# A change to a kernel

A Trainium2 kernel in Tile for eight cores. Each change is traced through the code before it is run; then its result is given, and at the end why.

## The inputs

From the reference program:

~~~python
D_MODEL = 2048
BATCH = 1
SEQ = 256
DEPTH = 1
D_FF = 5632
POOL_WINDOWS = (2, 4, 8, 16)
POOL_GROUPS = 4
POOL_GROUP_DIM = 256
POOL_WIDTH = POOL_GROUPS * POOL_GROUP_DIM
N_HEADS = 16
N_KV_GROUPS = 4
HEADS_PER_GROUP = N_HEADS // N_KV_GROUPS
HEAD_DIM = 128
Q_WIDTH = N_HEADS * HEAD_DIM
KV_WIDTH = N_KV_GROUPS * HEAD_DIM
CMP_BLOCK = 32
CMP_STRIDE = 16
CMP_HIDDEN = 256
SEL_BLOCK = 64
SEL_TOPK = 16
WINDOW = 512
NSA_Q_BLOCK = 64
N_NSA_BRANCHES = 3
FORCE_BONUS = 1000.0
IN_WIDTH = POOL_WIDTH + Q_WIDTH + 6 * KV_WIDTH + N_NSA_BRANCHES * N_HEADS + 2 * D_MODEL
RMS_EPS = 1e-6
kernel_name = 'hybrid_pool_nsa_macaron_block'
_drawn_inputs = setup_float32
def setup_float32(seed: int = 0) -> dict:
    key = jax.random.key(0)
    k = jax.random.split(key, 23)
    L = DEPTH
    f32 = jnp.float32
    def w(kk, shape, fan_in):
        return jax.random.normal(kk, shape, f32) * (fan_in ** -0.5)
    def gain(kk, shape):
        return 1.0 + 0.02 * jax.random.normal(kk, shape, f32)
    return {
        'x': jax.random.normal(k[0], (BATCH, SEQ, D_MODEL), f32),
        'ffn1_norm': gain(k[1], (L, D_MODEL)),
        'ffn1_w_gate': w(k[2], (L, D_MODEL, D_FF), D_MODEL),
        'ffn1_w_up': w(k[3], (L, D_MODEL, D_FF), D_MODEL),
        'ffn1_w_down': w(k[4], (L, D_FF, D_MODEL), D_FF),
        'mix_norm': gain(k[5], (L, D_MODEL)),
        'w_in': w(k[6], (L, D_MODEL, IN_WIDTH), D_MODEL),
        'pool_w': w(k[7], (L, POOL_GROUPS, POOL_GROUP_DIM, POOL_GROUP_DIM), POOL_GROUP_DIM),
        'pool_scale': gain(k[8], (L, POOL_WIDTH)),
        'cmp_pe_k': 0.1 * jax.random.normal(k[9], (L, CMP_BLOCK, HEAD_DIM), f32),
        'cmp_pe_v': 0.1 * jax.random.normal(k[10], (L, CMP_BLOCK, HEAD_DIM), f32),
        'cmp_k_w1': w(k[11], (L, CMP_BLOCK * HEAD_DIM, CMP_HIDDEN), CMP_BLOCK * HEAD_DIM),
        'cmp_k_w2': w(k[12], (L, CMP_HIDDEN, HEAD_DIM), CMP_HIDDEN),
        'cmp_v_w1': w(k[13], (L, CMP_BLOCK * HEAD_DIM, CMP_HIDDEN), CMP_BLOCK * HEAD_DIM),
        'cmp_v_w2': w(k[14], (L, CMP_HIDDEN, HEAD_DIM), CMP_HIDDEN),
        'w_pool_up': w(k[15], (L, POOL_WIDTH, D_MODEL), POOL_WIDTH),
        'w_nsa_up': w(k[16], (L, Q_WIDTH, D_MODEL), Q_WIDTH),
        'w_out': w(k[17], (L, D_MODEL, D_MODEL), D_MODEL),
        'ffn2_norm': gain(k[18], (L, D_MODEL)),
        'ffn2_w_gate': w(k[19], (L, D_MODEL, D_FF), D_MODEL),
        'ffn2_w_up': w(k[20], (L, D_MODEL, D_FF), D_MODEL),
        'ffn2_w_down': w(k[21], (L, D_FF, D_MODEL), D_FF),
        'final_norm': gain(k[22], (D_MODEL,)),
    }
def setup_float32(seed=0):
    import zlib
    import numpy as np
    out = dict(_drawn_inputs(seed))
    spreads = {}
    factors = {'ffn1_norm': 6.281,
     'mix_norm': 5.638,
     'pool_scale': 20.992,
     'cmp_pe_k': 111.962,
     'cmp_pe_v': 109.109,
     'ffn2_norm': 24.939,
     'final_norm': 22.712}
    for name, (base, spread) in spreads.items():
        noise = np.random.default_rng([zlib.crc32(name.encode()), seed]).standard_normal(out[name].shape)
        drawn = base * np.exp(spread * noise) if base else spread * noise
        out[name] = __import__('jax').numpy.asarray(drawn.astype(out[name].dtype))
    for name, factor in factors.items():
        out[name] = (out[name] * factor).astype(out[name].dtype)
    return out
def setup_inputs():
    return {k: jnp.asarray(v).astype(jnp.bfloat16) for k, v in setup_float32(0).items()}
~~~

## The kernel

This version passes the check below. Parts that the changes do not touch are left out, as marked.

~~~python
import ml_dtypes
import numpy as np
from concourse import bass, mybir
from concourse.replica_groups import get_cc_xor_peer_info
BF = mybir.dt.bfloat16
F32 = mybir.dt.float32
ALU = mybir.AluOpType
AF = mybir.ActivationFunctionType
AX = mybir.AxisListType
ET = mybir.EngineType
D = 2048
KT = 16
FF = 704
NEG = -1e30
SCALE = 128 ** -0.5
EPS = 1e-6
WINS = (2, 4, 8, 16)
def input_shard_spec():
    r = ("core_a", "core_b", "hbm")
    return {
        "ffn1_w_gate": (None, None, r),
        "ffn1_w_up": (None, None, r),
# ... lines 23 to 41 left out
    ident = np.eye(128, dtype=np.float32)
# ... lines 43 to 58 left out
def kernel(tc, ins, outs):
    nc = tc.nc
    V, S, P, T = nc.vector, nc.scalar, nc.gpsimd, nc.tensor
# ... lines 62 to 68 left out
    with contextlib.ExitStack() as st:
# ... lines 70 to 72 left out
        pq = st.enter_context(tc.psum_pool(name="pq", bufs=2))
        st.enter_context(tc.manual_schedule())
        def sb(shape, dt, name, tag=None):
            return sp.tile(shape, dt, name=name, tag=tag or name)
        def bank(name, dt=F32):
            return pp.tile([128, 512 if dt == F32 else 1024], dt, name=name, tag="ps")
        def small(name, dt=F32):
            return pq.tile([128, 512 if dt == F32 else 1024], dt, name=name, tag="sm")
        def mm(o, l, r, start, stop):
            return T.matmul(o, l, r, start=start, stop=stop, skip_group_check=True)
        H = (0, 1)
        bufA = [sb([128, 8, 384], BF, f"bufA_{h}") for h in H]
        bufB = [sb([128, 8, 258], BF, f"bufB_{h}") for h in H]
        kvr = [sb([128, 6, 128], BF, f"kvr_{h}") for h in H]
        ppr = [sb([128, 8, 32], F32, f"ppr_{h}") for h in H]
        kcr = [sb([128, 2, 2, 64], BF, f"kcr_{h}") for h in H]
        def view(t, n):
            v = t[:].rearrange("p r f -> p (r f)")[:, :8 * n]
            return v.rearrange("p (r f) -> p r f", r=8)
        rs1 = [view(t, 256) for t in bufA]
        hr1 = [view(t, 258) for t in bufB]
        brc = [view(t, 384) for t in bufA]
        bufC = sb([128, 8, 256], BF, "bufC")
        mrc = [view(bufB[0], 256), view(bufC, 256)]
        hr2 = [view(t, 258) for t in bufA]
        rs2 = [view(t, 256) for t in bufB]
        frc0 = view(bufA[0], 260)
        frc1 = [view(bufA[1], 192), view(bufC, 70)]
        shared = [t[:] for g in (bufA, bufB, kvr, ppr, kcr, [bufC]) for t in g]
        loads = []
        def after(i, j):
            tc.add_manual_dep(
                i.ins, j.ins.name,
                mybir.DependencyInfo(mybir.DependencyClass.Sync, mybir.DependencyReason.DATA),
                reason="load order",
            )
        named = {}
        def load(dst, src, label=None):
            i = nc.sync.dma_start(out=dst, in_=src)
            if label:
                named[label] = i
            size = 1
            for n in dst.shape:
                size *= n
            cost = max(size * 2 / 330e3, 0.36)
            room, j = 5.0 - cost, len(loads)
            while j and loads[j - 1][1] <= room:
                j -= 1
                room -= loads[j][1]
            if j:
                after(i, loads[j - 1][0])
            loads.append((i, cost))
            return i
        const = sb([128, 417], BF, "const")
        xt = sb([128, 2, D], BF, "xt")
        g1r = sb([128, 128], BF, "g1r")
# ... lines 129 to 131 left out
        xv = ins["x"][0].rearrange("(h p) d -> p h d", p=128)
        def load_x(c):
            load(xt[:, :, 512 * c:512 * c + 512], xv[:, :, 512 * c:512 * c + 512])
        def load_gu(wg, wu, nm, tags, between=None):
            tiles = []
            for c in range(4):
                t = wp.tile([128, 4, 2 * FF], BF, name=f"{nm}_{c}", tag=tags[c])
                for a in range(2):
                    if between and (c, a) != (3, 1):
                        between(2 * c + a)
                    r = slice(512 * c + 256 * a, 512 * c + 256 * a + 256)
                    if between and c + a == 0:
                        for k in range(2):
                            load(t[:, k, :FF], wg[0, 128 * k:128 * k + 128, :])
                            load(t[:, k, FF:], wu[0, 128 * k:128 * k + 128, :])
                        continue
                    load(t[:, 2 * a:2 * a + 2, :FF], wg[0, r, :].rearrange("(k p) n -> p k n", p=128), f"{nm}{4 * c + 2 * a}")
                    load(t[:, 2 * a:2 * a + 2, FF:], wu[0, r, :].rearrange("(k p) n -> p k n", p=128), f"{nm}{4 * c + 2 * a + 1}")
                tiles.append(t)
            return tiles
        wdl = wp.tile([128, D], BF, name="wdl", tag="wdl")
        def load_down(wd, nm, tags):
            tiles = []
            for c in range(3):
                t = wp.tile([128, 2 if c < 2 else 1, D], BF, name=f"{nm}_{c}", tag=tags[c])
                for a in range(2):
                    r = 256 * c + 128 * a
                    n = 128 if r < 640 else 64
                    v = t[:, a] if r < 640 else wdl[:]
                    load(v[:n, :1024], wd[0, r:r + n, :1024], f"{nm}{4 * c + 2 * a}")
                    load(v[:n, 1024:], wd[0, r:r + n, 1024:], f"{nm}{4 * c + 2 * a + 1}")
                    tiles.append(v)
            return tiles
        gu1 = load_gu(ins["ffn1_w_gate"], ins["ffn1_w_up"], "gu1", ["ga", "gb", "gc", "gd"], lambda i: load_x({0: 0, 2: 1, 3: 2, 5: 3}[i]) if i in (0, 2, 3, 5) else None)
        xs = sb([128, 2, 256], BF, "xs", tag="kvs_0")
        wd1 = load_down(ins["ffn1_w_down"], "wd1", ["wd_0", "wd_1", "wd_2"])
        gm = sb([128, 2], BF, "gm")
        g2 = sb([128, 2], BF, "g2")
        psc = sb([128, 1], BF, "psc")
        gfin = sb([128, 256], BF, "gfin")
# ... lines 172 to 174 left out
        w1 = wp.tile([128, KT, 512], BF, name="w1", tag="w1")
        wtm = wp.tile([128, KT, 304], BF, name="wtm", tag="wtm")
        w2 = [wp.tile([128, KT, 256], BF, name=f"w2_{i}", tag=("ga", "gb")[i]) for i in range(2)]
        win = ins["w_in"][0]
        def load_in(dst, c0, off, n, kk, label=None):
            src = win[1024 * kk:1024 * kk + 1024, bass.ds(off, n)] if not isinstance(off, int) else \
                win[1024 * kk:1024 * kk + 1024, off:off + n]
            load(dst[:, 8 * kk:8 * kk + 8, c0:c0 + n], src.rearrange("(k p) n -> p k n", p=128), label)
# ... lines 183 to 189 left out
        cw1 = wp.tile([128, 2, 4, 256], BF, name="cw1", tag="cw1")
        cw2 = wp.tile([128, 2, 2, 128], BF, name="cw2", tag="cw2")
        pw = wp.tile([128, 2, 128], BF, name="pw", tag="pw")
        wpu = wp.tile([128, 8, 256], BF, name="wpu", tag="wd_2")
        wnu = wp.tile([128, KT, 256], BF, name="wnu", tag="wd_0")
        wo = wp.tile([128, KT, 256], BF, name="wo", tag="wd_1")
        def load_w2(i):
            for k in H:
                load_in(w2[i], 0, 6192 + 2048 * i + 256 * pid, 256, k, f"w2{i}{k}")
        def load_quarter(t, nm, a):
            load(t[:, 4 * a:4 * a + 4], ins[nm][0, 512 * a:512 * a + 512].rearrange("(k p) n -> p k n", p=128), f"{nm}{a}")
# ... lines 201 to 207 left out
        for i, nm in enumerate(("k", "v")):
            load(cw2[:, i], ins[f"cmp_{nm}_w2"][0].rearrange("(k p) n -> p k n", p=128), f"cw2{i}")
        load(pw[:], ins["pool_w"][0, 0].rearrange("(k p) n -> p k n", p=128))
        load_w2(1)
        for a in range(2):
            load(wpu[:, 4 * a:4 * a + 4], ins["w_pool_up"][0, 512 * a:512 * a + 512].rearrange("(k p) n -> p k n", p=128), f"wpu{a}")
        for a in range(4):
            load_quarter(wnu, "w_nsa_up", a)
        for a in range(4):
            load_quarter(wo, "w_out", a)
        gu2 = load_gu(ins["ffn2_w_gate"], ins["ffn2_w_up"], "gu2", ["w1", "gc", "gd", "ga"])
        ident = const[:, 0:128]
        maskb = const[:, 128:384]
        maska = const[:, 256:384]
        maskc = (const[:, 384:400], const[:, 400:416])
        mean = const[:, 416:417]
        zz = sb([128, 512], BF, "zz", tag="pr")
        V.memset(zz[:], 0.0)
        wps = small("wps")
        for _ in range(6):
            mm(wps[:], zz[:, :128], zz[:], True, True)
        identf = sb([128, 128], F32, "identf")
        V.tensor_copy(out=identf[:], in_=ident)
        onesf = sb([128, 128], F32, "onesf")
        V.memset(onesf[:], 1.0)
        mhalf = sb([128, 1], F32, "mhalf")
        V.memset(mhalf[:], -0.5)
        def tofloat(src, n, name):
            t = sb([128, n], F32, name)
            V.tensor_copy(out=t[:], in_=src)
            return t
# ... lines 239 to 241 left out
        cc = st.enter_context(
            tc.collective(replica_groups=[list(range(8))], shared_outs=shared, sems=24)
        )
        sems = iter(cc.sems)
        unread, sent = [], []
        def done_sem():
            if not unread:
                unread.append(next(sems))
            return unread[0]
        def bcast(dst, src, **kw):
            s = next(sems)
            done = done_sem()
            inc = cc.remote_dma_broadcast_einops(dst.bitcast(F32), src.bitcast(F32), remote_sem=s, local_sem=done, **kw)
            cc.wait_inc(s, inc, acquire=[dst])
            unread.append(src)
        def sources_read():
            done, srcs = unread[0], unread[1:]
            inc = P.remote_dma_broadcast_local_sem_inc * len(srcs) + 16 * (len(sent) // 2)
            srcs += sent
            sent.clear()
            cc.wait_inc(done, inc, acquire_for_writing=srcs, block_collective=True)
            unread.clear()
        mark = sb([128, 128], BF, "mark")
        def release(label):
            after(named[label], P.memset(mark[:], 0.0))
        def allgather(dst, src):
            bcast(dst, src, repeat="R p f -> S p R f")
        def alltoall(dst, src):
            bcast(dst, src, rearrange="R p S f -> S p R f")
        def quad_exchange(h):
# ... lines 272 to 274 left out
            for arm in tc.SwitchCoreId([ET.Pool], n=128):
# ... lines 276 to 296 left out
                cc.remote_dma_fused(out_, local_sem=done)
            cc.wait_inc(s, 16, acquire=[dst[:], kcr[h][:]])
            sent.append(src[:])
            sent.append(kvp[h][:])
        def rms_cols(ssq, name):
            b = sb([128, 1], F32, name + "_b")
            P.tensor_tensor(out=b[:], in0=ssq, in1=mhalf[:], op=ALU.pow)
            return b
        def rms_bcast(rstd, dst, name):
            dg = sb([128, 128], F32, name + "_dg")
            V.tensor_scalar(out=dg[:], in0=identf[:], scalar1=rstd[:, 0:1], scalar2=None, op0=ALU.mult)
            ps = small(name + "_ps")
            T.matmul(ps[:, :128], onesf[:], dg[:], start=True, stop=True)
            V.tensor_copy(out=dst, in_=ps[:, :128])
        def bc(ap, n, w):
            return ap.unsqueeze(1).to_broadcast([128, n, w])
        def joint(tiles, nm):
            t = wp.tile([128, KT, 128], BF, name=nm, tag="joint")
            def part(k0, n, eng):
                eng(
                    out=t[:, k0:k0 + n, :].rearrange("p k (a c) -> p k a c", a=2),
                    in_=tiles[k0 // 4][:, k0 % 4:k0 % 4 + n].rearrange("p k (a c) -> p k a c", a=2)[:, :, :, 640:704],
                )
            return t, part
        def wcol(tiles, k, i):
            kind, j = i
            if kind == "x":
                return j[:, k, :]
            t = tiles[k // 4][:, k % 4, :]
            if kind == "g":
                return t[:, 128 * j:128 * j + 128]
            return t[:, FF + 128 * j:FF + 128 * j + 128]
# ... lines 329 to 335 left out
        V.memset(warm[:], 0.0)
        S.activation(out=warm[:], in_=warm[:], func=AF.Silu)
        g1f = sb([128, KT], F32, "g1f")
        agrp = nc.scalar.partition_id() // 2
        small_loads = [
            (gm[:], ins["mix_norm"][0].rearrange("(k p) -> p k", p=128)),
            (g2[:], ins["ffn2_norm"][0].rearrange("(k p) -> p k", p=128)),
            (psc[:], ins["pool_scale"][0].rearrange("(k p) -> p k", p=128)),
            (gfin[:], ins["final_norm"][:].partition_broadcast(128)),
            (pek[:4, 0, :], ins["cmp_pe_k"][0]),
            (pek[:4, 1, :], ins["cmp_pe_v"][0]),
            (pmat[:], pool_d[bass.ds(agrp, 1)].rearrange("a p f -> p (a f)")),
        ]
        def xchunk(c):
            if c == 0:
                gps = small("g1p")
                T.matmul(gps[:, :KT], g1r[:], ident[:, :KT], start=True, stop=True)
                V.tensor_copy(out=g1f[:], in_=gps[:, :KT])
            ps = small(f"xtp{c}", BF)
            for j in range(4):
                k = 4 * c + j
                for h in H:
                    T.transpose(ps[:, 256 * j + 128 * h:256 * j + 128 * h + 128], xt[:, h, 128 * k:128 * k + 128], ident)
            for j in range(4):
                k = 4 * c + j
                if j % 2 == 0:
                    V.tensor_scalar(out=xT[:, k, :], in0=ps[:, 256 * j:256 * j + 256], scalar1=g1f[:, k:k + 1], scalar2=None, op0=ALU.mult)
                else:
                    S.activation(out=xT[:, k, :], in_=ps[:, 256 * j:256 * j + 256], func=AF.Copy, scale=g1f[:, k:k + 1])
            if c < 3:
                xsquare(c + 1)
        def xsquare(c):
            for h in H:
                S.activation(out=junk[:], in_=xt[:, h, 512 * c:512 * c + 512], func=AF.Square, scale=D ** -0.5, accum_out=ssx[:, h, c:c + 1])
        order1 = [0, 1, 2, 3, 4, 5]
        banks = {i: bank(f"f1_{i}") for i in order1}
        def f1mm(i, k):
            b = banks[i]
            if i < 5:
                mm(b[:, :256], wcol(gu1, k, ("g", i)), xT[:, k, :], k == 0, k == KT - 1)
                mm(b[:, 256:], wcol(gu1, k, ("u", i)), xT[:, k, :], False, k == KT - 1)
            else:
                mm(b[:, :256], wcol(gu1, k, ("x", jt1)), xT[:, k, :], k == 0, k == KT - 1)
        gsi = {}
        def f1scale(i):
# ... lines 381 to 386 left out
            else:
                V.tensor_tensor(out=gs[:64, 0, :], in0=banks[i][:64, :256], in1=rbc1[:64], op=ALU.mult)
                S.activation(out=si[:64], in_=gs[:64, 0, :], func=AF.Silu)
                V.tensor_tensor(out=gs[:64, 1, :], in0=banks[i][64:128, :256], in1=rbc1[64:128], op=ALU.mult)
        def f1prod(i):
            gs, si = gsi[i]
            n = 128 if i < 5 else 64
            V.tensor_tensor(out=hid1[:n, i, :], in0=gs[:n, 1, :], in1=si[:n], op=ALU.mult)
# ... lines 395 to 397 left out
        for c in range(3):
            for a in range(2):
                jpart1(4 * c + 2 * a, 2, P.tensor_copy)
                for k in range(4 * c + 2 * a, 4 * c + 2 * a + 2):
                    for i in order1:
                        f1mm(i, k)
                    if k == (2 if c == 0 else 4 * c + 1):
                        xchunk(c + 1)
                for _ in range(1 + (c + a == 0)):
                    o, i = small_loads.pop(0)
                    nc.scalar.dma_start(out=o, in_=i)
        ssq = sb([128, 2], F32, "ssq")
        V.tensor_reduce(out=ssq[:], in_=ssx[:], axis=AX.X, op=ALU.add)
        rbc1 = sb([128, 256], F32, "rbc1", tag="pps_0")
        rxa = sb([128, 2], F32, "rxa")
        V.tensor_scalar(out=rxa[:], in0=ssq[:], scalar1=EPS, scalar2=None, op0=ALU.add)
        rx = sb([128, 2], F32, "rx")
        P.tensor_tensor(out=rx[:], in0=rxa[:], in1=mhalf[:].to_broadcast([128, 2]), op=ALU.pow)
        for a in range(2):
            jpart1(12 + 2 * a, 2, P.tensor_copy)
        P.tensor_scalar(out=halfi[:], in0=ident, scalar1=0.5, scalar2=None, op0=ALU.mult)
        rxd = sb([128, 256], F32, "rxd", tag="sum_b")
        for h in H:
# ... lines 421 to 434 left out
        V.tensor_copy(out=xs[:], in_=xt[:, :, bass.ds(256 * vpid, 256)])
        gmf = tofloat(gm[:], 2, "gmf")
        g2f = tofloat(g2[:], 2, "g2f")
        pscf = tofloat(psc[:], 1, "pscf")
        yp1 = sb([128, 2, KT, 128], BF, "yp1", tag="xT")
        def d1mm(ps, j, m, k, h, first, last):
            mm(ps[:, 128 * j:128 * j + 128], wd1[k][:, 128 * m:128 * m + 128], hid1[:, k, 128 * h:128 * h + 128], first, last)
        def d1evict(h, b, ps, eng):
            eng(out=yp1[:, h, 4 * b:4 * b + 4, :].rearrange("p a b -> p (a b)"), in_=ps[:])
# ... lines 444 to 475 left out
        def send1(h):
            alltoall(rs1[h], yp1[:, h].rearrange("p (s m) f -> p s (m f)", s=8))
        def sum8(src, name):
            a = sb([128, 4, 256], BF, name + "_a", tag="sum_a")
            V.tensor_tensor(out=a[:], in0=src[:, 0:4, :], in1=src[:, 4:8, :], op=ALU.add)
            b = sb([128, 2, 256], F32, name + "_b", tag="sum_b")
            V.tensor_tensor(out=b[:], in0=a[:, 0:2, :], in1=a[:, 2:4, :], op=ALU.add)
            c = sb([128, 256], F32, name + "_c", tag="sum_c")
            V.tensor_tensor(out=c[:], in0=b[:, 0, :], in1=b[:, 1, :], op=ALU.add)
            return c
        def share_a(hT, gf, name):
            pay = sb([128, 258], BF, name + "_pay")
            sq = sb([128, 2, 128], BF, name + "_sq")
            S.activation(out=sq[:], in_=hT[:], func=AF.Square)
            for m in range(2):
                V.tensor_scalar(out=pay[:, 128 * m:128 * m + 128], in0=hT[:, m, :], scalar1=gf[:, m:m + 1], scalar2=None, op0=ALU.mult)
            return pay, sq
        def share_b(ps_, dst, name):
            pay, sq = ps_
            ps = small(name + "_ss")
            for m in range(2):
                mm(ps[:, 0:1], sq[:, m, :], mean, m == 0, m == 1)
            V.tensor_scalar(out=pay[:, 256:258].bitcast(F32), in0=ps[:, 0:1], scalar1=EPS / 8, scalar2=None, op0=ALU.add)
            allgather(dst, pay[:])
        h1T = [sb([128, 2, 128], F32, f"h1T_{h}") for h in H]
        h2T = [sb([128, 2, 128], F32, f"h2T_{h}") for h in H]
        def resid1(h):
            c = sum8(rs1[h], f"s1_{h}")
            V.scalar_tensor_tensor(out=h1T[h][:], in0=c[:].rearrange("p (a b) -> p a b", a=2), scalar=0.5, in1=xrT[:, :, 128 * h:128 * h + 128], op0=ALU.mult, op1=ALU.add)
            return share_a(h1T[h], gmf, f"sh1_{h}")
        def resid1_pe(h):
            ps = small(f"s1_{h}")
            o = ps[:, :256]
            for r in range(8):
                mm(o, halfi[:], rs1[h][:, r, :], r == 0, False)
            mm(o.rearrange("p (a b) -> p a b", a=2), ident, xrT[:, :, 128 * h:128 * h + 128], False, True)
            v = o.rearrange("p (a b) -> p a b", a=2)
            r = share_a(v, gmf, f"sh1_{h}")
            S.copy(out=h1T[h][:], in_=v)
            return r
        def norm_a(src, name):
            q = sb([128, 1], F32, name + "_q")
            V.tensor_reduce(out=q[:], in_=src.bitcast(F32)[:, :, 128:129].rearrange("p r o -> p o r"), axis=AX.X, op=ALU.add)
            rt = rms_cols(q[:], name)
            dg = sb([128, 128], F32, name + "_dg")
            V.tensor_scalar(out=dg[:], in0=identf[:], scalar1=rt[:, 0:1], scalar2=None, op0=ALU.mult)
            return rt, dg
        def norm_b(ra, name):
            rt, dg = ra
            rb = sb([128, 128], F32, name + "_bc")
            ps = small(name + "_ps")
            T.matmul(ps[:, :128], onesf[:], dg[:], start=True, stop=True)
            S.copy(out=rb[:], in_=ps[:, :128])
            return rt, rb
        def kslice(t, k):
            return t[:, k // 2, 128 * (k % 2):128 * (k % 2) + 128]
# ... lines 532 to 535 left out
        def resid_x():
            psx = small("xrp", BF)
            for m in range(2):
                for h in H:
                    T.transpose(psx[:, 256 * m + 128 * h:256 * m + 128 * h + 128], xs[:, h, 128 * m:128 * m + 128], ident)
            V.tensor_copy(out=xrT[:].rearrange("p a b -> p (a b)"), in_=psx[:, :512])
# ... lines 542 to 545 left out
        S.activation(out=warm[:], in_=warm[:], func=AF.Exp)
# ... lines 547 to 551 left out
        tg = [sb([128, 512], BF, f"tg_{h}") for h in H]
        pj1bank = {}
        def pj1(h, ms=(2, 3, 0, 1)):
            if ms[0] == 2:
                pj1bank[h] = bank(f"pj1_{h}")
            ps = pj1bank[h]
            for m in ms:
                for k in range(KT):
                    mm(ps[:, 128 * m:128 * m + 128], w1[:, k, 128 * m:128 * m + 128], kslice(hr1[h], k), k == 0, k == KT - 1)
            return ps
        def pj1_out(h, ps):
            rt, rb = nrm1[h]
            p3 = ps[:].rearrange("p (a b) -> p a b", a=4)
            V.tensor_tensor(out=kvs[h][:, 0:256].rearrange("p (a b) -> p a b", a=2), in0=p3[:, 2:4], in1=bc(rb[:], 2, 128), op=ALU.mult)
        def pj1_kvp(h, ps):
            rt, rb = nrm1[h]
            p3 = ps[:].rearrange("p (a b) -> p a b", a=4)
            for g in range(2):
                V.tensor_tensor(
                    out=kvp[h][:, :, 32 * g:32 * g + 32].rearrange("p k (c q) -> p k c q", q=4),
                    in0=p3[:, 2 + g].rearrange("p (c k q) -> p k c q", c=8, k=4),
                    in1=rb[:].rearrange("p (c k q) -> p k c q", c=8, k=4), op=ALU.mult)
        def pj1_q(h, ps):
            rt, rb = nrm1[h]
            p3 = ps[:].rearrange("p (a b) -> p a b", a=4)
            V.tensor_tensor(out=qT[h][:], in0=p3[:, 0:2], in1=bc(rb[:], 2, 128), op=ALU.mult)
        pjtbank = {}
        def pjt_mm(h, k0, k1):
            if k0 == 0:
                pjtbank[h] = bank(f"pjt_{h}")
            for k in range(k0, k1):
                mm(pjtbank[h][:, :304], kslice(hr1[h], k), wtm[:, k, :], k == 0, k == KT - 1)
        def pjt_out(h):
            rt, rb = nrm1[h]
            ps2 = pjtbank[h]
            S.activation(out=kvs[h][:, 256:512], in_=ps2[:, 0:256], func=AF.Copy, scale=rt[:, 0:1])
            quad_exchange(h)
        def gates(h):
            rt, rb = nrm1[h]
            ps2 = pjtbank[h]
            rh = sb([128, 1], F32, f"rth_{h}")
            V.tensor_scalar(out=rh[:], in0=rt[:], scalar1=0.5, scalar2=None, op0=ALU.mult)
            gt = sb([128, 48], F32, f"gt_{h}")
            S.activation(out=gt[:], in_=ps2[:, 256:304], func=AF.Tanh, scale=rh[:, 0:1])
            V.tensor_scalar(out=gsel[h][:], in0=gt[:].rearrange("p (b n) -> p b n", b=3)[:, :, bass.ds(2 * vpid, 2)], scalar1=0.5, scalar2=0.5, op0=ALU.mult, op1=ALU.add)
        pj2bank = {}
        def pj2(h, m, k0=0, k1=KT):
            a = m // 2
            if m % 2 == 0 and k0 == 0:
                pj2bank[h, a] = bank(f"pj2_{h}{a}")
            ps = pj2bank[h, a]
            for k in range(k0, k1):
                mm(ps[:, 128 * (m % 2):128 * (m % 2) + 128], w2[a][:, k, 128 * (m % 2):128 * (m % 2) + 128], kslice(hr1[h], k), k == 0, k == KT - 1)
        def pj2_out(h, a):
            rt, rb = nrm1[h]
            gl = sb([128, 2, 128], F32, f"gl_{h}{a}", tag=f"gs1_{a}")
            V.tensor_tensor(out=gl[:], in0=pj2bank[h, a][:, :256].rearrange("p (a b) -> p a b", a=2), in1=bc(rb[:], 2, 128), op=ALU.mult)
            S.activation(out=tg[h][:, 256 * a:256 * a + 256], in_=gl[:].rearrange("p a b -> p (a b)"), func=AF.Tanh, scale=0.5)
        att = [{}, {}]
        HX = sb([128, 4, 16], F32, "HX")
        HB = sb([128, 4, 128], BF, "HB")
        P.memset(HB[:], 0.0)
        pcs = [sb([128, 2, 128], BF, f"pc_{h}") for h in H]
        for h in H:
            P.memset(pcs[h][:], 0.0)
        bpay = [sb([128, 384], BF, f"bpay_{h}") for h in H]
        def cmp1(h):
            cmp1_x(h)
            cmp1_mm(h)
        def cmp1_x(h):
            cx = att[h]["cx"] = sb([128, 2, 32, 4], BF, f"cx_{h}", tag="cx")
            for i in range(2):
                V.tensor_tensor(out=cx[:, i], in0=kcr[h][:, i].rearrange("p a (c q) -> p (a c) q", q=4), in1=bc(peT[:, i, :], 32, 4), op=ALU.add)
        def cmp1_mm(h):
            cx = att[h]["cx"]
            ps = small(f"cp_{h}")
            for i in range(2):
                for m in range(2):
                    o = ps[:, 32 * (2 * i + m):32 * (2 * i + m) + 32]
                    for q in range(4):
                        mm(o, cw1[:, i, q, 128 * m:128 * m + 128], cx[:, i, :, q], q == 0, q == 3)
            pps = sb([128, 4, 2, 32], F32, f"pps_{h}")
            src = ps[:, :128].rearrange("p (b g c) -> p g b c", b=4, g=4)
            V.tensor_copy(out=pps[:, :, 0, :].rearrange("p g (b c) -> p g b c", b=4), in_=src)
            S.copy(out=pps[:, :, 1, :].rearrange("p g (b c) -> p g b c", b=4), in_=src)
            alltoall(ppr[h][:], pps[:].rearrange("p g s f -> p (g s) f"))
        hsum = [sb([128, 2, 32], F32, f"hsum_{h}") for h in H]
        def poolmix(h):
            ps = small(f"pm_{h}")
            for j in range(2):
                o = ps[:, 128 * j:128 * j + 128]
                if h == 0:
                    mm(o, kvr[0][:, 4 + j], pmat[:, 0:128], True, True)
                else:
                    mm(o, kvr[0][:, 4 + j], pmat[:, 128:256], True, False)
                    mm(o, kvr[1][:, 4 + j], pmat[:, 256:384], False, True)
            pl = sb([128, 2, 128], BF, f"pl_{h}")
            S.copy(out=pl[:].rearrange("p a b -> p (a b)"), in_=ps[:, :256])
            return pl
        def poolmix_b(h, pl):
            ps2 = small(f"pa_{h}")
            for j in range(2):
                mm(ps2[:, :128], pw[:, j, :], pl[:, j, :], j == 0, j == 1)
            S.activation(out=bpay[h][:, 256:384], in_=ps2[:, :128], func=AF.Copy, scale=pscf[:, 0:1])
        def cmp2a(h):
            n = 7 if h == 0 else 15
            V.tensor_reduce(out=hsum[h][:], in_=ppr[h][:].rearrange("p (s r) f -> p s f r", s=2), axis=AX.X, op=ALU.add)
            a = [hsum[h][:, s_].rearrange("p (g c) -> p g c", g=4) for s_ in range(2)]
            if h == 0:
                V.tensor_tensor(out=HX[:, :, 0:7], in0=a[0][:, :, 0:7], in1=a[1][:, :, 1:8], op=ALU.add)
                lo = 0
            else:
                pa = hsum[0][:, 0].rearrange("p (g c) -> p g c", g=4)
                V.tensor_tensor(out=HX[:, :, 7:8], in0=pa[:, :, 7:8], in1=a[1][:, :, 0:1], op=ALU.add)
                V.tensor_tensor(out=HX[:, :, 8:15], in0=a[0][:, :, 0:7], in1=a[1][:, :, 1:8], op=ALU.add)
                lo = 7
            th = sb([128, 4, 16], F32, f"th_{h}")
            S.activation(out=th[:, :, lo:n], in_=HX[:, :, lo:n], func=AF.Tanh, scale=0.5)
            att[h]["hb"] = th, lo, n
            att[h]["c2n"] = n
        def cmp2hb(h):
            th, lo, n = att[h]["hb"]
            V.scalar_tensor_tensor(out=HB[:, :, lo:n], in0=th[:, :, lo:n], scalar=1.0, in1=HX[:, :, lo:n], op0=ALU.add, op1=ALU.mult)
# ... lines 675 to 685 left out
        def attn_s(h, b):
            a = att[h]
            if b == 0:
                a["mx"] = sb([128, 4], F32, f"mx_{h}")
                a["sview"] = []
            if h == 0:
                sbk = bank("sc0")
                s4 = sbk[:].rearrange("p (a b) -> p a b", a=4)
                for b in range(2):
                    for e in range(2):
                        mm(s4[:, 2 * b + e], qT[0][:, e, :], kvr[0][:, b], b + e == 0, False)
                mm(s4, ident, bc(maska, 4, 128), False, True)
                a["sview"] = [s4[:, j] for j in range(4)]
                return s4
            sbk = bank(f"sc1{b}")
            s2 = sbk[:].rearrange("p (a b) -> p a b", a=2)
            for e in range(2):
                for kb in range(2):
                    mm(s2[:, e, 128 * kb:128 * kb + 128], qT[1][:, e, :], kvr[kb][:, b], e + kb == 0, False)
            mm(s2, ident, bc(maskb, 2, 256), False, True)
            a["sview"] += [s2[:, 0], s2[:, 1]]
            return s2
        def attn_mx(h, b, sv):
            o = att[h]["mx"][:] if h == 0 else att[h]["mx"][:, 2 * b:2 * b + 2]
            V.tensor_reduce(out=o, in_=sv, axis=AX.X, op=ALU.max)
# ... lines 711 to 731 left out
        def diag(cd):
            cf, dg = cd
            for j in range(4):
                if j < 2:
                    V.tensor_scalar(out=dg[:, j, :], in0=ident, scalar1=cf[:, j:j + 1], scalar2=None, op0=ALU.mult)
                else:
                    S.activation(out=dg[:, j, :], in_=ident, func=AF.Copy, scale=cf[:, j:j + 1])
            return dg
        def attn_e(h, js=None):
            a = att[h]
            w = 128 * (h + 1)
            if not js or js[0] == 0:
                a["pr"] = sb([128, 4, w], BF, f"pr_{h}", tag="pr")
            a["sm"] = exps(h, a["sview"], a["mx"], [a["pr"][:, j, :] for j in range(4)], "s", js, a.get("sm"))
        def attn_e2(h):
            a = att[h]
            a["cd"] = coef(h, a["sm"], gsel[h][:, 1:3].rearrange("p a b -> p (a b)"), "s", 4)
        def attn_c1(h):
            a = att[h]
            a["n"], a["kc"], a["vc"] = cmp2b(h, a["c2n"])
        def attn_c(h):
            a = att[h]
            n, kc = a["n"], a["kc"]
            cb = small(f"scc_{h}")
            c2 = cb[:, :2 * n].rearrange("p (a b) -> p a b", a=2)
            for e in range(2):
                mm(c2[:, e], qT[h][:, e, :], kc[:, 0:n], e == 0, False)
            mm(c2, ident, bc(maskc[h][:, 0:n], 2, n), False, True)
            mx = sb([128, 2], F32, f"mxc_{h}")
            V.tensor_reduce(out=mx[:], in_=c2, axis=AX.X, op=ALU.max)
            a["c2"] = c2, mx
        def attn_ce(h):
            a = att[h]
            n = a["n"]
            c2, mx = a["c2"]
            pc = a["pc"] = pcs[h]
            a["smc"] = exps(h, [c2[:, e] for e in range(2)], mx, [pc[:, e, 0:n] for e in range(2)], "c")
        def attn_c2(h):
            a = att[h]
            a["dgc"] = coef(h, a["smc"], gsel[h][:, 0], "c", 2)
        def attn_p(h):
            a = att[h]
            nk = h + 1
            pr, dg = a["pr"], a["dg"]
            a["pt"] = sb([128, 4 * nk, 128], BF, f"pt_{h}", tag="sum_a")
            a["ptb"] = []
            for b in range(nk):
                ps = bank(f"pt_{h}{b}")
                for j in range(4):
                    mm(ps[:, 128 * j:128 * j + 128], pr[:, j, 128 * b:128 * b + 128], dg[:, j, :], j == 0, True)
                a["ptb"].append(ps)
        def attn_pe(h, b, eng):
            a = att[h]
            eng(out=a["pt"][:, 4 * b:4 * b + 4, :].rearrange("p a b -> p (a b)"), in_=a["ptb"][b][:])
        def attn_pc(h):
            a = att[h]
            n = a["n"]
            ps = small(f"ptc_{h}")
            for e in range(2):
                mm(ps[:, 128 * e:128 * e + 128], a["pc"][:, e, :], a["dgc"][:, e, :], e == 0, True)
            pct = a["pct"] = sb([128, 256], BF, f"pct_{h}")
            S.copy(out=pct[:], in_=ps[:, :256])
        def attn_o(h):
            nk = h + 1
            po = att[h]["po"] = bank(f"po_{h}")
            for e in range(2):
                for b in range(2):
                    for kb in range(nk):
                        mm(po[:, 128 * e:128 * e + 128], kvr[kb][:, 2 + b], att[h]["pt"][:, 4 * kb + 2 * b + e, :], e + b + kb == 0, False)
        def attn_oc(h):
            a = att[h]
            n, po = a["n"], a["po"]
            for e in range(2):
                mm(po[:, 128 * e:128 * e + 128], a["vc"][:], a["pct"][:, 128 * e:128 * e + 128], False, True)
            V.tensor_copy(out=bpay[h][:, 0:256], in_=po[:, :256])
            allgather(brc[h], bpay[h][:])
        upbank = {}
        def up(h):
            up_a(h)
            up_a_out(h)
            up_b(h)
            up_out(h)
        def up_a(h):
            ps = bank(f"upa_{h}")
            for j in range(2):
                for r in range(8):
                    mm(ps[:, 128 * j:128 * j + 128], wpu[:, r, 128 * j:128 * j + 128], brc[h][:, r, 256:384], r == 0, r == 7)
            upbank[h] = [ps]
        def up_a_out(h):
            t = sb([128, 2, 256], F32, f"mg_{h}", tag="sum_b")
            V.scalar_tensor_tensor(out=t[:, 0], in0=tg[h][:, 0:256], scalar=1.0, in1=upbank[h][0][:, :256], op0=ALU.add, op1=ALU.mult)
            upbank[h] = bank(f"up_{h}"), t
        def up_b(h, k0=0, k1=KT):
            ps = upbank[h][0]
            for j in range(2):
                for k in range(k0, k1):
                    mm(ps[:, 128 * j:128 * j + 128], wnu[:, k, 128 * j:128 * j + 128], kslice(brc[h], k), k == 0 and (j == 0 or k1 == KT), k == KT - 1)
        def up_out(h):
            up_out_a(h)
            up_out_b(h)
        def up_out_a(h):
            ps, t = upbank[h]
            V.scalar_tensor_tensor(out=t[:, 1], in0=tg[h][:, 256:512], scalar=1.0, in1=ps[:, :256], op0=ALU.add, op1=ALU.mult)
        def up_out_b(h):
            ps, t = upbank[h]
            mp = sb([128, 256], BF, f"mp_{h}")
            V.tensor_tensor(out=mp[:], in0=t[:, 0], in1=t[:, 1], op=ALU.add)
            allgather(mrc[h], mp[:])
        h2tok = [sb([128, 256], F32, f"h2tok_{h}") for h in H]
        def wout_mm(h, ps, j0, j1):
            if ps is None:
                ps = bank(f"wo_{h}")
            for j, k in [(j, k) for j in range(2) for k in range(KT)][j0:j1]:
                mm(ps[:, 128 * j:128 * j + 128], wo[:, k, 128 * j:128 * j + 128], kslice(mrc[h], k), k == 0, k == KT - 1)
            return ps
        def wout_fin(h, ps):
            V.scalar_tensor_tensor(out=h2T[h][:], in0=ps[:, :256].rearrange("p (a b) -> p a b", a=2), scalar=0.5, in1=h1T[h][:], op0=ALU.mult, op1=ALU.add)
            return share_a(h2T[h], g2f, f"sh2_{h}")
        def wout(h):
            return wout_fin(h, wout_mm(h, None, 0, 32))
        def wout_tok(h):
            pt = small(f"h2t_{h}")
            for j in range(2):
                T.transpose(pt[:, 128 * j:128 * j + 128], h2T[h][:, j, :], identf[:])
            S.copy(out=h2tok[h][:], in_=pt[:, :256])
        hid2 = [hid1[:, :, 128 * h:128 * h + 128] for h in H]
        jt2, jpart2 = joint(gu2, "jt2")
        nrm2 = [None, None]
        def ffn2_part(h, b, ps, k0, k1):
            if b < 2:
                tl = [("g", 2 * b), ("g", 2 * b + 1), ("u", 2 * b), ("u", 2 * b + 1)]
            else:
                tl = [("x", jt2), ("g", 4), ("u", 4)]
            for m, i in enumerate(tl):
                for k in range(k0, k1):
                    first = k == 0 and (m == 0 or k1 == KT)
                    mm(ps[:, 128 * m:128 * m + 128], wcol(gu2, k, i), kslice(hr2[h], k), first, k == KT - 1)
        def ffn2_mm(h, b):
            ps = bank(f"f2_{h}{b}")
            ffn2_part(h, b, ps, 0, KT)
            return ps
# ... lines 873 to 892 left out
        PC = ((0, 192), (192, 64))
# ... lines 894 to 910 left out
            def ev(i):
                b, s0, s1 = blk[i]
                eng = S.copy if i in (0, 2, 4) else V.tensor_copy
                o = pss[i][:, 64 * s0:64 * s1]
                if h == 0:
                    eng(out=y[:, 512 * b + 64 * s0:512 * b + 64 * s1], in_=o)
                else:
                    dst = yv[0][:, :, 64 * b:64 * b + 64] if b < 3 else yv[1][:, s0:s1]
                    eng(out=dst, in_=o.rearrange("p (s f) -> p s f", f=64))
# ... lines 920 to 974 left out
            def store(q, r0, r1):
                q.dma_start(out=rows[:, r0:r1], in_=ob[:, r0:r1])
            def vscale(r0, r1):
                for t, o, n in parts:
                    V.tensor_scalar(out=ob[:, r0:r1, o:o + n], in0=t[:, r0:r1, 0:n], scalar1=rt[:, 0:1], scalar2=None, op0=ALU.mult)
# ... lines 980 to 987 left out
        def nrm1a(h):
            nrm1[h] = norm_a(hr1[h], f"n1_{h}")
        def nrm1b(h):
            nrm1[h] = norm_b(nrm1[h], f"n1_{h}")
        nrm1a(0)
        pay1 = resid1(1)
        p1 = pj1(0)
# ... lines 995 to 1007 left out
        for i in range(2):
            T.matmul(pps_[:, 4 * i:4 * i + 4], pek[:, i, :], ident[:, :4], start=True, stop=True)
        V.tensor_copy(out=peT[:].rearrange("p a b -> p (a b)"), in_=pps_[:, :8])
        nrm1a(1)
        pj2(0, 0)
        pj2(0, 1, 0, 10)
        pj1(1, (2, 3))
        nrm1b(1)
        pj2(0, 1, 10, 16)
        cmp1_x(0)
        sv = attn_s(0, 0)
        cmp1_mm(0)
        release("w_nsa_up0")
        attn_mx(0, 0, sv)
        pl = poolmix(0)
        pj2_out(0, 0)
        attn_e(0)
        p1 = pj1(1, (0, 1))
        cmp2a(0)
        attn_e2(0)
        cmp2hb(0)
        att[0]["dg"] = diag(att[0]["cd"])
        pj1_out(1, p1)
        pjt_mm(1, 0, 12)
        attn_c1(0)
        pjt_mm(1, 12, KT)
        attn_c(0)
        pj1_kvp(1, p1)
        pjt_out(1)
        release("w_out1")
        attn_ce(0)
        attn_p(0)
        attn_pe(0, 0, V.tensor_copy)
        attn_c2(0)
        pj1_q(1, p1)
        poolmix_b(0, pl)
        pj2(0, 2)
        attn_o(0)
        pj2(0, 3, 0, 8)
        attn_pc(0)
        pj2(0, 3, 8, 12)
        attn_oc(0)
        release("w_out3")
        gates(1)
        pj2(0, 3, 12, 16)
        todo = [(m, k) for m in range(4) for k in range(KT)]
        def fill(n):
            for m, k in todo[:n]:
                pj2(1, m, k, k + 1)
            del todo[:n]
        fill(13)
        cmp1_x(1)
        sv0 = attn_s(1, 0)
        attn_mx(1, 0, sv0)
        cmp1_mm(1)
        release("gu21")
        sv1 = attn_s(1, 1)
        attn_mx(1, 1, sv1)
        pl = poolmix(1)
        attn_e(1)
        pj2_out(0, 1)
        fill(10)
        up_a(0)
        up_a_out(0)
        up_b(0, 0, 8)
        cmp2a(1)
        attn_e2(1)
        att[1]["dg"] = diag(att[1]["cd"])
        cmp2hb(1)
        up_b(0, 8, 16)
        up_out_a(0)
        attn_c1(1)
        attn_p(1)
        fill(2)
        attn_c(1)
        attn_pe(1, 1, S.copy)
        attn_ce(1)
        attn_pe(1, 0, V.tensor_copy)
        up_out_b(0)
        release("gu25")
        fill(12)
        attn_o(1)
        poolmix_b(1, pl)
        attn_c2(1)
        fill(8)
        attn_pc(1)
        fill(6)
        attn_oc(1)
        release("gu25")
        fill(9)
        pj2_out(1, 0)
        jpart2(0, 4, V.tensor_copy)
        S.activation(out=warm[:], in_=warm[:], func=AF.Silu)
        w0 = wout(0)
        fill(64)
        share_b(w0, hr2[0], "sh2_0")
        release("gu27")
        wout_tok(0)
        pj2_out(1, 1)
        up(1)
        release("gu29")
        nrm2[0] = norm_a(hr2[0], "n2_0")
        jpart2(4, 4, V.tensor_copy)
        f = [bank(f"f2_0{b}") for b in range(3)]
        for b in range(3):
            ffn2_part(0, b, f[b], 0, 4)
        nrm2[0] = norm_b(nrm2[0], "n2_0")
        ffn2_part(0, 0, f[0], 4, 8)
        w1_ = wout(1)
        ffn2_part(0, 1, f[1], 4, 8)
        ffn2_part(0, 2, f[2], 4, 8)
        share_b(w1_, hr2[1], "sh2_1")
        wout_tok(1)
        jpart2(8, 4, V.tensor_copy)
        for b in range(3):
# ... lines 1123 to 1138 left out
        S.activation(out=warm2[:], in_=warm2[:], func=AF.Sqrt)
# ... lines 1140 to 1145 left out
~~~

## The check

Each version is built for the chip and then run in the instruction-level simulator with its race detector on. The run must end, and the outputs must be finite and agree with the reference within bounds. A version can fail by a data race, a semaphore race, a deadlock, NaN or inf, wrong values, a read of memory that it has not written, or a refusal by the build. The simulator fills memory that was never written with NaN and refuses most reads of bytes that still belong to an earlier tile. Tile gives a tile its slot at its first write; tiles of one tag take their slots in the order in which the code first writes them, while other ready work may be reordered; a deadlock over slots is found when the kernel is built.

## Change 1, to the kernel above

~~~diff
--- before.py
+++ after.py
@@ -81,7 +81,7 @@
         def mm(o, l, r, start, stop):
             return T.matmul(o, l, r, start=start, stop=stop, skip_group_check=True)
         H = (0, 1)
-        bufA = [sb([128, 8, 384], BF, f"bufA_{h}") for h in H]
+        bufA = [sb([128, 8, 260], BF, f"bufA_{h}") for h in H]
         bufB = [sb([128, 8, 258], BF, f"bufB_{h}") for h in H]
         kvr = [sb([128, 6, 128], BF, f"kvr_{h}") for h in H]
         ppr = [sb([128, 8, 32], F32, f"ppr_{h}") for h in H]
@@ -91,14 +91,15 @@
             return v.rearrange("p (r f) -> p r f", r=8)
         rs1 = [view(t, 256) for t in bufA]
         hr1 = [view(t, 258) for t in bufB]
-        brc = [view(t, 384) for t in bufA]
+        brc = [view(t, 256) for t in bufA]
+        plr = [sb([128, 8, 128], BF, f"plr_{h}") for h in H]
         bufC = sb([128, 8, 256], BF, "bufC")
         mrc = [view(bufB[0], 256), view(bufC, 256)]
         hr2 = [view(t, 258) for t in bufA]
         rs2 = [view(t, 256) for t in bufB]
         frc0 = view(bufA[0], 260)
         frc1 = [view(bufA[1], 192), view(bufC, 70)]
-        shared = [t[:] for g in (bufA, bufB, kvr, ppr, kcr, [bufC]) for t in g]
+        shared = [t[:] for g in (bufA, bufB, kvr, ppr, kcr, plr, [bufC]) for t in g]
         loads = []
         def after(i, j):
             tc.add_manual_dep(
@@ -162,7 +163,7 @@
                     load(v[:n, 1024:], wd[0, r:r + n, 1024:], f"{nm}{4 * c + 2 * a + 1}")
                     tiles.append(v)
             return tiles
-        gu1 = load_gu(ins["ffn1_w_gate"], ins["ffn1_w_up"], "gu1", ["ga", "gb", "gc", "gd"], lambda i: load_x({0: 0, 2: 1, 3: 2, 5: 3}[i]) if i in (0, 2, 3, 5) else None)
+        gu1 = load_gu(ins["ffn1_w_gate"], ins["ffn1_w_up"], "gu1", ["ga", "gb", "gc", "gd"], lambda i: load_x({0: 0, 1: 1, 3: 2, 5: 3}[i]) if i in (0, 1, 3, 5) else None)
         xs = sb([128, 2, 256], BF, "xs", tag="kvs_0")
         wd1 = load_down(ins["ffn1_w_down"], "wd1", ["wd_0", "wd_1", "wd_2"])
         gm = sb([128, 2], BF, "gm")
@@ -223,8 +224,8 @@
         mean = const[:, 416:417]
         zz = sb([128, 512], BF, "zz", tag="pr")
         V.memset(zz[:], 0.0)
-        wps = small("wps")
-        for _ in range(6):
+        wps = bank("wps")
+        for _ in range(7):
             mm(wps[:], zz[:, :128], zz[:], True, True)
         identf = sb([128, 128], F32, "identf")
         V.tensor_copy(out=identf[:], in_=ident)
@@ -347,15 +348,18 @@
             (pmat[:], pool_d[bass.ds(agrp, 1)].rearrange("a p f -> p (a f)")),
         ]
         def xchunk(c):
-            if c == 0:
-                gps = small("g1p")
-                T.matmul(gps[:, :KT], g1r[:], ident[:, :KT], start=True, stop=True)
-                V.tensor_copy(out=g1f[:], in_=gps[:, :KT])
             ps = small(f"xtp{c}", BF)
             for j in range(4):
                 k = 4 * c + j
                 for h in H:
                     T.transpose(ps[:, 256 * j + 128 * h:256 * j + 128 * h + 128], xt[:, h, 128 * k:128 * k + 128], ident)
+                if k == 1:
+                    gps = small("g1p")
+                    T.matmul(gps[:, :KT], g1r[:], ident[:, :KT], start=True, stop=True)
+                    V.tensor_copy(out=g1f[:], in_=gps[:, :KT])
+            if c == 0:
+                for _ in range(2):
+                    mm(wps[:, :256], zz[:, :128], zz[:, :256], True, True)
             for j in range(4):
                 k = 4 * c + j
                 if j % 2 == 0:
@@ -401,7 +405,7 @@
                 for k in range(4 * c + 2 * a, 4 * c + 2 * a + 2):
                     for i in order1:
                         f1mm(i, k)
-                    if k == (2 if c == 0 else 4 * c + 1):
+                    if k == 4 * c + 1:
                         xchunk(c + 1)
                 for _ in range(1 + (c + a == 0)):
                     o, i = small_loads.pop(0)
@@ -614,7 +618,8 @@
         pcs = [sb([128, 2, 128], BF, f"pc_{h}") for h in H]
         for h in H:
             P.memset(pcs[h][:], 0.0)
-        bpay = [sb([128, 384], BF, f"bpay_{h}") for h in H]
+        bpay = [sb([128, 256], BF, f"bpay_{h}") for h in H]
+        ppay = [sb([128, 128], BF, f"ppay_{h}") for h in H]
         def cmp1(h):
             cmp1_x(h)
             cmp1_mm(h)
@@ -652,7 +657,8 @@
             ps2 = small(f"pa_{h}")
             for j in range(2):
                 mm(ps2[:, :128], pw[:, j, :], pl[:, j, :], j == 0, j == 1)
-            S.activation(out=bpay[h][:, 256:384], in_=ps2[:, :128], func=AF.Copy, scale=pscf[:, 0:1])
+            S.activation(out=ppay[h][:], in_=ps2[:, :128], func=AF.Copy, scale=pscf[:, 0:1])
+            allgather(plr[h][:], ppay[h][:])
         def cmp2a(h):
             n = 7 if h == 0 else 15
             V.tensor_reduce(out=hsum[h][:], in_=ppr[h][:].rearrange("p (s r) f -> p s f r", s=2), axis=AX.X, op=ALU.add)
@@ -803,7 +809,7 @@
             n, po = a["n"], a["po"]
             for e in range(2):
                 mm(po[:, 128 * e:128 * e + 128], a["vc"][:], a["pct"][:, 128 * e:128 * e + 128], False, True)
-            V.tensor_copy(out=bpay[h][:, 0:256], in_=po[:, :256])
+            V.tensor_copy(out=bpay[h][:], in_=po[:, :256])
             allgather(brc[h], bpay[h][:])
         upbank = {}
         def up(h):
@@ -815,13 +821,16 @@
             ps = bank(f"upa_{h}")
             for j in range(2):
                 for r in range(8):
-                    mm(ps[:, 128 * j:128 * j + 128], wpu[:, r, 128 * j:128 * j + 128], brc[h][:, r, 256:384], r == 0, r == 7)
+                    mm(ps[:, 128 * j:128 * j + 128], wpu[:, r, 128 * j:128 * j + 128], plr[h][:, r, :], r == 0, r == 7)
             upbank[h] = [ps]
+            att[h]["upa"] = ps
         def up_a_out(h):
             t = sb([128, 2, 256], F32, f"mg_{h}", tag="sum_b")
-            V.scalar_tensor_tensor(out=t[:, 0], in0=tg[h][:, 0:256], scalar=1.0, in1=upbank[h][0][:, :256], op0=ALU.add, op1=ALU.mult)
-            upbank[h] = bank(f"up_{h}"), t
+            V.scalar_tensor_tensor(out=t[:, 0], in0=tg[h][:, 0:256], scalar=1.0, in1=att[h]["upa"][:, :256], op0=ALU.add, op1=ALU.mult)
+            att[h]["mg"] = t
         def up_b(h, k0=0, k1=KT):
+            if k0 == 0:
+                upbank[h] = [bank(f"up_{h}")]
             ps = upbank[h][0]
             for j in range(2):
                 for k in range(k0, k1):
@@ -830,12 +839,12 @@
             up_out_a(h)
             up_out_b(h)
         def up_out_a(h):
-            ps, t = upbank[h]
+            ps, t = upbank[h][0], att[h]["mg"]
             V.scalar_tensor_tensor(out=t[:, 1], in0=tg[h][:, 256:512], scalar=1.0, in1=ps[:, :256], op0=ALU.add, op1=ALU.mult)
         def up_out_b(h):
-            ps, t = upbank[h]
+            t = att[h]["mg"]
             mp = sb([128, 256], BF, f"mp_{h}")
-            V.tensor_tensor(out=mp[:], in0=t[:, 0], in1=t[:, 1], op=ALU.add)
+            (V if h else P).tensor_tensor(out=mp[:], in0=t[:, 0], in1=t[:, 1], op=ALU.add)
             allgather(mrc[h], mp[:])
         h2tok = [sb([128, 256], F32, f"h2tok_{h}") for h in H]
         def wout_mm(h, ps, j0, j1):
@@ -1021,8 +1030,11 @@
         attn_mx(0, 0, sv)
         pl = poolmix(0)
         pj2_out(0, 0)
+        pj1(1, (0,))
+        poolmix_b(0, pl)
+        release("w_nsa_up1")
+        p1 = pj1(1, (1,))
         attn_e(0)
-        p1 = pj1(1, (0, 1))
         cmp2a(0)
         attn_e2(0)
         cmp2hb(0)
@@ -1034,48 +1046,50 @@
         attn_c(0)
         pj1_kvp(1, p1)
         pjt_out(1)
-        release("w_out1")
+        release("w_out0")
         attn_ce(0)
         attn_p(0)
         attn_pe(0, 0, V.tensor_copy)
         attn_c2(0)
         pj1_q(1, p1)
-        poolmix_b(0, pl)
         pj2(0, 2)
         attn_o(0)
         pj2(0, 3, 0, 8)
         attn_pc(0)
-        pj2(0, 3, 8, 12)
+        pj2(0, 3, 8, 14)
         attn_oc(0)
         release("w_out3")
         gates(1)
-        pj2(0, 3, 12, 16)
+        pj2(0, 3, 14, 16)
         todo = [(m, k) for m in range(4) for k in range(KT)]
         def fill(n):
             for m, k in todo[:n]:
                 pj2(1, m, k, k + 1)
             del todo[:n]
-        fill(13)
+        up_a(0)
+        fill(3)
         cmp1_x(1)
+        pj2_out(0, 1)
         sv0 = attn_s(1, 0)
         attn_mx(1, 0, sv0)
         cmp1_mm(1)
-        release("gu21")
+        release("gu20")
         sv1 = attn_s(1, 1)
         attn_mx(1, 1, sv1)
         pl = poolmix(1)
+        up_b(0, 0, 6)
+        poolmix_b(1, pl)
+        release("gu21")
         attn_e(1)
-        pj2_out(0, 1)
-        fill(10)
-        up_a(0)
         up_a_out(0)
-        up_b(0, 0, 8)
+        up_b(0, 6, 16)
         cmp2a(1)
+        up_out(0)
+        release("gu22")
         attn_e2(1)
+        cmp2hb(1)
         att[1]["dg"] = diag(att[1]["cd"])
-        cmp2hb(1)
-        up_b(0, 8, 16)
-        up_out_a(0)
+        fill(16)
         attn_c1(1)
         attn_p(1)
         fill(2)
@@ -1083,29 +1097,30 @@
         attn_pe(1, 1, S.copy)
         attn_ce(1)
         attn_pe(1, 0, V.tensor_copy)
-        up_out_b(0)
-        release("gu25")
         fill(12)
         attn_o(1)
-        poolmix_b(1, pl)
         attn_c2(1)
         fill(8)
+        w0ps = wout_mm(0, None, 0, 4)
         attn_pc(1)
-        fill(6)
+        w0ps = wout_mm(0, w0ps, 4, 10)
         attn_oc(1)
-        release("gu25")
-        fill(9)
-        pj2_out(1, 0)
+        release("gu24")
         jpart2(0, 4, V.tensor_copy)
         S.activation(out=warm[:], in_=warm[:], func=AF.Silu)
-        w0 = wout(0)
+        w0 = wout_fin(0, wout_mm(0, w0ps, 10, 32))
+        fill(16)
+        pj2_out(1, 0)
+        share_b(w0, hr2[0], "sh2_0")
+        release("gu25")
+        up_a(1)
+        wout_tok(0)
         fill(64)
-        share_b(w0, hr2[0], "sh2_0")
+        pj2_out(1, 1)
+        up_a_out(1)
+        up_b(1)
+        up_out(1)
         release("gu27")
-        wout_tok(0)
-        pj2_out(1, 1)
-        up(1)
-        release("gu29")
         nrm2[0] = norm_a(hr2[0], "n2_0")
         jpart2(4, 4, V.tensor_copy)
         f = [bank(f"f2_0{b}") for b in range(3)]
~~~

### Trace

1. The diff in order.
- `bufA` goes from 8x384 to 8x260 bf16. `brc` becomes a 256-wide view. New shared tiles `plr_0` and `plr_1` are 8x128 bf16.
- `load_x(1)` is issued at i=1 instead of i=2.
- `wps` moves from tag "sm" to tag "ps", with 7 matmuls, plus two more in `xchunk(0)`. `g1p` is written after the transposes of k=1. `xchunk(1)` runs at k=1.
- `bpay` is 256 wide, and a new `ppay` of 128 is sent to `plr` by an added `allgather` per half.
- `up_a` reads `plr`. State moves to `att[h]["upa"]` and `att[h]["mg"]`. `up_b` allocates its own bank. The final add for h=0 goes to GpSimd.
- The main sequence is reordered: `poolmix_b`, `up_a`, `fill`, `wout_mm`, and the `release` labels.

2. Do all views still fit `bufA`? A row holds 8*260 = 2080 elements. The views take 8*256 (`rs1`, `brc`), 8*258 (`hr2`), 8*260 (`frc0`) and 8*192 (`frc1[0]`). The largest is exactly 2080, so nothing overruns.
Space: `bufA` loses 2*8*124*2 = 3968 bytes per partition, `plr` adds 4096, and 768 becomes 512+256 for the payloads. Growth is 128 bytes before padding. The total cannot be formed from the printed lines.

3. Load order. The call `between(2 * c + a)` gives 0, 1, 2, ..., 6. The lambda looks up only 0, 1, 3, 5, and all four are keys, so all four x chunks load. `xchunk(1)` at k=1 reads `xt` chunk 1, and its `xsquare(2)` reads chunk 2; both are tracked loads with no gating label. At c=1 and c=2 the test matches k=5 and k=9 as before, and xT 4..7 is written before `f1mm(i, 4)`.

4. Early PSUM. Six `f1_*` banks are live together and "sm" holds two, so "ps" has six of the eight banks. `wps` now takes one first. Does `f1_5` deadlock on it? The last `wps` access is in `xchunk(0)`, whose call lies in the omitted lines before the loop (the loop calls only 1..3). The first `f1mm` comes after, so `wps` is releasable by TensorE work already issued. `zz` (tag "pr") is read there too, long before `pr_0`.
In "sm", `xtp0` and `g1p` fill both slots. `g1f` is written from `g1p` before the scaling reads it, and `if k == 1` is true only for c=0. `g1p` has a different bank from `xtp0`, so its start flag touches none of the transposes.

5. New exchange. `allgather(plr[h][:], ppay[h][:])` casts to F32: dst [128,8,64], src [128,64], which fits "R p f -> S p R f". `ppay` is written by ScalarE before the send, all 128 columns. `up_a` reads `plr[h][:, r, :]` for r 0..7, after the acquire on `dst`. `plr` aliases no other view, so no remote write can overtake an earlier reader in it.

6. Semaphores. Each `bcast` takes one from 24. The printed users are send1 2, sh1 2, quad 2, cmp 2, brc 2, mrc 2, sh2 2, and now plr 2, making 16. The final exchanges are omitted; from `rs2`, `frc0`, `frc1` and `PC`, perhaps six more, plus one per `sources_read` group. That comes to about 23 or 24. Whether it exceeds 24 is not decided by shown lines. `sources_read` takes its count from `len(srcs)`, so `ppay` is counted automatically, and no call lies among the printed reordered lines.

7. Is `mrc[0]` sent while some core still reads `hr1[0]` in `bufB[0]`? `pj2(0, 3, 14, 16)` reads `hr1[0]` after `attn_oc(0)` has been issued, so the brc exchange alone does not order it. A peer's send needs its `up_out_b(0)`, which reads `t[:, 1]`, written by VectorE in `up_out_a` after `cmp2a(1)` on that queue. `cmp2a(1)` reads all of `ppr[1]`, so it waits for every core's `cmp1_mm(1)`, whose matmuls follow `pj2(0, 3, 14, 16)` on TensorE. The Trainium skill's page on TensorE states that matmuls complete in program order. Moving the add to GpSimd keeps the link through `t`. Closed.

8. Other aliases. `hr2[0]` lands over `brc[0]`; its sender needs all `mrc[0]`, and each core sends `mrc[0]` only after its whole `up_b(0)`. `hr2[1]` over `brc[1]` has the same chain through `up_b(1)` and `mrc[1]`. `rs2[1]` over `hr1[1]`: the last reader is now `fill(64)`, after the send of `hr2[0]`. The peers' `rs2[1]` needs `hr2[1]`, sent after `wout(1)`, later on TensorE than that fill. `rs2[0]` over `mrc[0]` follows `hr2[0]`, sent after all of `wout(0)`.

9. Live "ps" banks in the new order. `pj2_00`, `pj1_1`, `sc0` make 3; later `pj1_1`, `pjt_1`, `pt_00` make 3; `pjt_1`, `pj2_01`, `po_0` make 3. `up_a(0)` and `fill(3)` bring `pj2_01`, `upa_0`, `pj2_10`; `pj2_out(0, 1)` frees one. `sc10`, `sc11` and `up_0` then give 5 with `upa_0` and `pj2_10`. `attn_e(1)` and `up_a_out(0)` free three. Near the end `pj2_10`, `pj2_11`, `po_1`, `wo_0` make 4. The peak of 5 is below 6.
In "sm", `pa_0` and `pa_1` are each evacuated at once by ScalarE, so no slot is held across a later request.

10. Fill count: 3+16+2+12+8+16 = 57, then `fill(64)` takes the last 7. `pj2_out(1, 0)` needs 32 and has 57. `pj2_out(1, 1)` follows the last 7. `pj2_out(0, 1)` follows `pj2(0, 3, 14, 16)`.

11. Accumulation flags. `up_b(0, 0, 6)` starts only at j=0, k=0; j=1 finds clear bits and overwrites; 6..16 never starts again. That matches the skill's PSUM rule for two groups in a bank. `up_b(1)` has k1=16, so j=1 starts after j=0 is complete. `wout_mm` split 0..4..10..32 starts j=1 at item 16, after j=0 finished. `pj1(1, (0,))` and `(1,)` reuse `pj1bank[1]`, whose earlier columns are complete.
`up_b` overwrites `upbank[0]`, but `up_a_out` reads `att[h]["upa"]`, so no name is lost.

12. Does any release wait on its own load? `pw` precedes every label released from here on, so `poolmix_b(0)` is not gated by them. `w_nsa_up1` opens after it, before `up_b(0, 0, 6)`; `w_out0` and `w_out3` open before any `wout_mm`. `gu20`, `gu21`, `gu22` open tile 0 before `jpart2(0, 4)`. `gu24`, `gu25`, `gu27` open tile 1 before `jpart2(4, 4)`. All labels exist, since `gu2` has no `between`. `gu20` uses slot w1, last read by `pj1(1, (1,))`. `gu2_3` uses ga, freed at the 32nd fill item. `wout_mm(0, None, 0, 4)` makes TensorE await `mrc[0]`, which depends on no core's `attn_oc(1)`.

13. GpSimd add: inputs `t` are fp32 in SBUF and output `mp` is bf16 in SBUF, no PSUM operand, so it is legal. Tag sum_b: `mg_1` is first written after `mg_0`'s last read. `cmp2hb(1)` before `diag` still precedes `attn_c1(1)`.

14. No fault was found in the printed lines. The riskiest new access is the remote write of `mrc[0]` over `hr1[0]`, closed by `cmp2a(1)` ahead of `up_out(0)` on VectorE. What remains open is the semaphore pool of 24 and the SBUF margin, both resting on unseen lines. The forecast is a pass.

Verdict before the run: it passes the check (chance of passing: 81 in 100).

### Result

The version passed the check.

## Why change 1 passed

A near version deadlocked:

~~~text
concourse.bass_interp.DeadlockException: Deadlock detected!
Tile g1p_285 (needed by I-286, InstMatmult from kernel.py::358) is waiting for a slot of tag 'sm' of pool 'pq' (bufs=2); all of that tag's slots are held by wps_240, xtp0_280.
If the tiles on a line above must be live at the same time, raise bufs= for their tag or give some of them another tag.
Core 0, ins I-195, InstDMACopy from kernel.py::112 deadlocked waiting for instruction I-701, InstMemset from kernel.py::267 to complete in instruction I-195
Core 0, ins I-196, InstDMACopy from kernel.py::112 deadlocked waiting for instruction I-195, InstDMACopy from kernel.py::112 to start in instruction I-196
[cut]
~~~

From that version to this one:

~~~diff
--- before.py
+++ after.py
@@ -225,5 +225,5 @@
         zz = sb([128, 512], BF, "zz", tag="pr")
         V.memset(zz[:], 0.0)
-        wps = small("wps")
+        wps = bank("wps")
         for _ in range(7):
             mm(wps[:], zz[:, :128], zz[:], True, True)
~~~

The easiest place to break is the tag "sm" of pool "pq", which has `bufs=2`. In `xchunk(0)` the tile `xtp0` is written first, then `gps = small("g1p")` is needed while `xtp0` is still live: its readers scale by `g1f`, and `g1f` is copied from `g1p`. So `xtp0` cannot be freed before `g1p` has had a slot. The change also gives `wps` two later matmuls, `mm(wps[:, :256], zz[:, :128], zz[:, :256], True, True)`, coded after `g1p`.

`wps = bank("wps")` keeps it right. It puts `wps` under tag "ps", so `xtp0` and `g1p` have both "sm" slots.

The near version had `wps = small("wps")`. Its message says `g1p_285`, needed by I-286, waits while the slots are "held by wps_240, xtp0_280". Both holders' last uses come after `g1p`, so neither frees. The DMA lines of the message likely only follow from that stall.

The earlier kernel also had `wps` in "sm", but used it only in the first loop and wrote `g1p` before `xtp0`, so its slot could be freed in time.

The deciding rule is the message's: tiles live together under one tag need that many slots. That deadlock was found at build, so nothing of it reaches a chip.

The trace in hindsight. The forecast was right. Step 4 decided it: it put `wps` under "ps" and found that "`xtp0` and `g1p` fill both slots", which is why a third live "sm" tile would deadlock. Step 14 named a different access, `mrc[0]` over `hr1[0]`, as riskiest; its closing chain in step 7 holds in the code.

Recounted: 128 bytes of growth in step 2, 16 semaphores in step 6, five live banks in step 9, 57 fills with 7 left in step 10.

Step 4 rested on the left-out `xchunk(0)` call and an inferred six-bank "ps" pool; steps 2 and 6 left the SBUF margin and the final exchanges' semaphores open. The result settles those doubts: the build accepted the space, the slots and the 24 semaphores.

To carry over. When a change moves a PSUM tile's first write or adds a later use, count that tag's tiles still live at each new first write, and check that at least one holder's last use does not lie behind the tile that is asking for a slot.
